# Deferred combination and split gate loads around the last expert groups of the MoE's second half, across the SP, PE, ACT and DVE queues

A Trainium2 kernel in raw Bass, reviewed for correctness before it was run.

## The reference

~~~python
import jax, jax.numpy as jnp
from jax import lax
import numpy as np
D_MODEL = 1024
BATCH = 1
SEQ = 256
DEPTH = 2
PLE_DIM = 256
SC_WIDTH = 512
SC_CONV = 3
GLA_HEADS = 4
GLA_DK = 64
GLA_DV = 128
GLA_GATE_RANK = 16
GLA_TAU = 16.0
GLA_CHUNK = 64
MLA_HEADS = 4
MLA_NOPE = 128
MLA_ROPE = 64
MLA_V = 128
MLA_Q_RANK = 256
MLA_KV_RANK = 128
ROPE_THETA = 10000.0
Q_BLOCK = 128
N_GROUPS = 8
EXPERTS_PER_GROUP = 8
N_EXPERTS = N_GROUPS * EXPERTS_PER_GROUP
TOP_K = 2
EXPERT_HIDDEN = 256
MOE_BLOCK = 128
DN_ALPHA = (2 * DEPTH) ** 0.25
DN_BETA = (8 * DEPTH) ** -0.25
LN_EPS = 1e-5
RMS_EPS = 1e-6
GLA_QK = GLA_HEADS * GLA_DK
GLA_VW = GLA_HEADS * GLA_DV
MLA_QK = MLA_NOPE + MLA_ROPE
MLA_VW = MLA_HEADS * MLA_V
IN_SPLIT_SIZES = (SC_WIDTH, SC_WIDTH, SC_WIDTH,
                  GLA_QK, GLA_QK, GLA_VW, GLA_GATE_RANK, GLA_VW,
                  MLA_Q_RANK, MLA_KV_RANK, MLA_ROPE,
                  D_MODEL, D_MODEL, D_MODEL)
IN_WIDTH = 3 * SC_WIDTH + 2 * GLA_QK + 2 * GLA_VW + GLA_GATE_RANK + MLA_Q_RANK + MLA_KV_RANK + MLA_ROPE + 3 * D_MODEL
BR_WIDTH = SC_WIDTH + GLA_VW + MLA_VW
kernel_name = "hybrid_conv_gla_mla_hmoe_deepnorm"
def _split_points():
    pts, acc = [], 0
    for s in IN_SPLIT_SIZES[:-1]:
        acc += s
        pts.append(acc)
    return pts
def layer_norm(x, g, b):
    xf = x.astype(jnp.float32)
    mu = jnp.mean(xf, axis=-1, keepdims=True)
    xc = xf - mu
    var = jnp.mean(xc * xc, axis=-1, keepdims=True)
    return (xc * lax.rsqrt(var + LN_EPS) * g + b).astype(x.dtype)
def rms_norm(x, g):
    xf = x.astype(jnp.float32)
    return (xf * lax.rsqrt(jnp.mean(xf * xf, axis=-1, keepdims=True) + RMS_EPS) * g).astype(x.dtype)
def rope_tables(positions, dim):
    inv = 1.0 / (ROPE_THETA ** (jnp.arange(0, dim, 2, dtype=jnp.float32) / dim))
    ang = positions.astype(jnp.float32)[..., None] * inv
    return jnp.cos(ang), jnp.sin(ang)
def apply_rope(x, cos, sin):
    xf = x.astype(jnp.float32)
    x1, x2 = jnp.split(xf, 2, axis=-1)
    c, s = cos[:, :, None, :], sin[:, :, None, :]
    return jnp.concatenate([x1 * c - x2 * s, x1 * s + x2 * c], axis=-1).astype(x.dtype)
def short_gated_conv(b_gate, c_gate, xv, w_conv):
    u = c_gate * xv
    y = lax.conv_general_dilated(u, w_conv[:, None, :].astype(u.dtype), window_strides=(1,),
                                 padding=[(SC_CONV - 1, 0)],
                                 dimension_numbers=('NWC', 'WIO', 'NWC'),
                                 feature_group_count=u.shape[-1])
    return b_gate * y
def gla_chunked(q, k, v, log_a, r, norm_g):
    B, S, _ = q.shape
    C, N, H = GLA_CHUNK, S // GLA_CHUNK, GLA_HEADS
    f32 = jnp.float32
    qf = q.astype(f32).reshape(B, N, C, H, GLA_DK) * (GLA_DK ** -0.5)
    kf = k.astype(f32).reshape(B, N, C, H, GLA_DK)
    vf = v.astype(f32).reshape(B, N, C, H, GLA_DV)
    g = log_a.astype(f32).reshape(B, N, C, H, GLA_DK)
    b = jnp.cumsum(g, axis=2)
    b_last = b[:, :, -1]
    q_e = qf * jnp.exp(b)
    k_e = kf * jnp.exp(-b)
    k_t = kf * jnp.exp(b_last[:, :, None] - b)
    causal = jnp.tril(jnp.ones((C, C), dtype=bool))
    a = jnp.einsum('bnihd,bnjhd->bnhij', q_e, k_e)
    a = jnp.where(causal, a, 0.0)
    o_intra = jnp.einsum('bnhij,bnjhe->bnihe', a, vf)
    kv = jnp.einsum('bnjhd,bnjhe->bnhde', k_t, vf)
    decay = jnp.exp(b_last)
    def step(state, inp):
        kv_n, d_n = inp
        return d_n[..., None] * state + kv_n, state
    _, s_prev = lax.scan(step, jnp.zeros((B, H, GLA_DK, GLA_DV), f32),
                         (jnp.moveaxis(kv, 1, 0), jnp.moveaxis(decay, 1, 0)))
    s_prev = jnp.moveaxis(s_prev, 0, 1)
    o_inter = jnp.einsum('bnihd,bnhde->bnihe', q_e, s_prev)
    o = (o_intra + o_inter).reshape(B, S, H, GLA_DV)
    o = rms_norm(o, norm_g) * jax.nn.silu(r.astype(f32).reshape(B, S, H, GLA_DV))
    return o.reshape(B, S, GLA_VW).astype(v.dtype)
def causal_block_attention(q, k, v):
    B, S, H, Dh = q.shape
    nqb = S // Q_BLOCK
    scale = Dh ** -0.5
    qb = jnp.moveaxis(q.reshape(B, nqb, Q_BLOCK, H, Dh), 1, 0)
    k_pos = jnp.arange(S)
    def one_block(args):
        q_blk, blk = args
        s = jnp.einsum('bqhd,bkhd->bhqk', q_blk, k, preferred_element_type=jnp.float32) * scale
        q_pos = blk * Q_BLOCK + jnp.arange(Q_BLOCK)
        s = jnp.where(k_pos[None, :] <= q_pos[:, None], s, -jnp.inf)
        pr = jax.nn.softmax(s, axis=-1)
        return jnp.einsum('bhqk,bkhd->bqhd', pr.astype(v.dtype), v)
    out = lax.map(one_block, (qb, jnp.arange(nqb)))
    return jnp.moveaxis(out, 0, 1).reshape(B, S, H, v.shape[-1])
def mla(c_q, c_kv, k_rope_raw, q_norm_g, kv_norm_g, w_uq, w_ukv, cos, sin):
    B, S, _ = c_q.shape
    H = MLA_HEADS
    q = (rms_norm(c_q, q_norm_g) @ w_uq).reshape(B, S, H, MLA_QK)
    q_nope, q_rope = q[..., :MLA_NOPE], q[..., MLA_NOPE:]
    kv = (rms_norm(c_kv, kv_norm_g) @ w_ukv).reshape(B, S, H, MLA_NOPE + MLA_V)
    k_nope, v = kv[..., :MLA_NOPE], kv[..., MLA_NOPE:]
    q_rope = apply_rope(q_rope, cos, sin)
    k_rope = apply_rope(k_rope_raw[:, :, None, :], cos, sin)
    q = jnp.concatenate([q_nope, q_rope], axis=-1)
    k = jnp.concatenate([k_nope, jnp.broadcast_to(k_rope, (B, S, H, MLA_ROPE))], axis=-1)
    return causal_block_attention(q, k, v).reshape(B, S, MLA_VW)
def hier_moe(x, w_grp, b_grp, w_exp, b_exp, w_gate, w_up, w_down):
    B, S, D = x.shape
    T = B * S
    xt = x.reshape(T, D)
    grp_logits = (xt @ w_grp).astype(jnp.float32) + b_grp
    grp_prob = jax.nn.softmax(grp_logits, axis=-1)
    g_top = jnp.argmax(grp_logits, axis=-1)
    p_g = jnp.take_along_axis(grp_prob, g_top[:, None], axis=1)[:, 0]
    exp_logits = jnp.einsum('td,dge->tge', xt, w_exp).astype(jnp.float32) + b_exp
    sel = jnp.take_along_axis(exp_logits, g_top[:, None, None], axis=1)[:, 0]
    top_vals, top_idx = lax.top_k(sel, TOP_K)
    weights = p_g[:, None] * jax.nn.softmax(top_vals, axis=-1)
    expert_id = g_top[:, None] * EXPERTS_PER_GROUP + top_idx
    A = T * TOP_K
    flat_e = expert_id.reshape(A).astype(jnp.int32)
    order = jnp.argsort(flat_e)
    sorted_e = flat_e[order]
    counts = jnp.zeros((N_EXPERTS,), jnp.int32).at[flat_e].add(1)
    padded = (counts + MOE_BLOCK - 1) // MOE_BLOCK * MOE_BLOCK
    pad_end = jnp.cumsum(padded)
    pad_start = pad_end - padded
    start = jnp.cumsum(counts) - counts
    dest = pad_start[sorted_e] + jnp.arange(A, dtype=jnp.int32) - start[sorted_e]
    nb = -(-A // MOE_BLOCK) + N_EXPERTS
    row_token = jnp.full((nb * MOE_BLOCK,), T, jnp.int32).at[dest].set((order // TOP_K).astype(jnp.int32))
    block_expert = jnp.minimum(jnp.searchsorted(pad_end, jnp.arange(nb) * MOE_BLOCK, side='right'),
                               N_EXPERTS - 1)
    x_pad = jnp.concatenate([xt, jnp.zeros((1, D), xt.dtype)], axis=0)
    def run_block(args):
        tok, e = args
        xb = x_pad[tok]
        h = jax.nn.silu(xb @ w_gate[e]) * (xb @ w_up[e])
        return h @ w_down[e]
    y_rows = lax.map(run_block, (row_token.reshape(nb, MOE_BLOCK), block_expert))
    y_rows = y_rows.reshape(nb * MOE_BLOCK, D)
    y_assign = jnp.zeros((A, D), y_rows.dtype).at[order].set(y_rows[dest])
    y = jnp.sum(y_assign.reshape(T, TOP_K, D).astype(jnp.float32) * weights[..., None], axis=1)
    return y.reshape(B, S, D).astype(x.dtype)
def setup_inputs(seed: int = 0) -> dict:
    key = jax.random.key(seed)
    ks = iter(jax.random.split(key, 32))
    f32 = jnp.float32
    def nrm(shape, fan_in, scale=1.0):
        return jax.random.normal(next(ks), shape, f32) * (scale * fan_in ** -0.5)
    def gain(shape):
        return 1.0 + 0.02 * jax.random.normal(next(ks), shape, f32)
    def bias(shape):
        return 0.01 * jax.random.normal(next(ks), shape, f32)
    L = DEPTH
    return {
        "x": jax.random.normal(next(ks), (BATCH, SEQ, D_MODEL), f32),
        "p": jax.random.normal(next(ks), (DEPTH, BATCH, SEQ, PLE_DIM), f32),
        "positions": jnp.broadcast_to(jnp.arange(SEQ, dtype=jnp.int32)[None, :], (BATCH, SEQ)),
        "ln0_g": gain((D_MODEL,)),
        "ln0_b": bias((D_MODEL,)),
        "w_in": nrm((L, D_MODEL, IN_WIDTH), D_MODEL),
        "w_conv": nrm((L, SC_CONV, SC_WIDTH), SC_CONV),
        "w_gla_gate": nrm((L, GLA_GATE_RANK, GLA_QK), GLA_GATE_RANK),
        "b_gla_gate": bias((L, GLA_QK)),
        "gla_norm_g": gain((L, GLA_DV)),
        "mla_q_norm_g": gain((L, MLA_Q_RANK)),
        "mla_kv_norm_g": gain((L, MLA_KV_RANK)),
        "w_uq": nrm((L, MLA_Q_RANK, MLA_HEADS * MLA_QK), MLA_Q_RANK),
        "w_ukv": nrm((L, MLA_KV_RANK, MLA_HEADS * (MLA_NOPE + MLA_V)), MLA_KV_RANK),
        "w_br": nrm((L, BR_WIDTH, D_MODEL), SC_WIDTH, DN_BETA),
        "w_o": nrm((L, D_MODEL, D_MODEL), D_MODEL, DN_BETA),
        "ln1_g": gain((L, D_MODEL)),
        "ln1_b": bias((L, D_MODEL)),
        "w_grp": nrm((L, D_MODEL, N_GROUPS), D_MODEL),
        "b_grp": bias((L, N_GROUPS)),
        "w_exp": nrm((L, D_MODEL, N_GROUPS, EXPERTS_PER_GROUP), D_MODEL),
        "b_exp": bias((L, N_GROUPS, EXPERTS_PER_GROUP)),
        "w_gate": nrm((L, N_EXPERTS, D_MODEL, EXPERT_HIDDEN), D_MODEL),
        "w_up": nrm((L, N_EXPERTS, D_MODEL, EXPERT_HIDDEN), D_MODEL, DN_BETA),
        "w_down": nrm((L, N_EXPERTS, EXPERT_HIDDEN, D_MODEL), EXPERT_HIDDEN, DN_BETA),
        "ln2_g": gain((L, D_MODEL)),
        "ln2_b": bias((L, D_MODEL)),
        "w_ple_gate": nrm((L, D_MODEL, D_MODEL), D_MODEL),
        "b_ple_gate": bias((L, D_MODEL)),
        "w_ple_up": nrm((L, PLE_DIM, D_MODEL), PLE_DIM, DN_BETA),
        "ln3_g": gain((L, D_MODEL)),
        "ln3_b": bias((L, D_MODEL)),
    }
def reference(x, p, positions, ln0_g, ln0_b, w_in, w_conv, w_gla_gate, b_gla_gate, gla_norm_g,
              mla_q_norm_g, mla_kv_norm_g, w_uq, w_ukv, w_br, w_o, ln1_g, ln1_b,
              w_grp, b_grp, w_exp, b_exp, w_gate, w_up, w_down, ln2_g, ln2_b,
              w_ple_gate, b_ple_gate, w_ple_up, ln3_g, ln3_b):
    cos, sin = rope_tables(positions, MLA_ROPE)
    split_pts = _split_points()
    x = layer_norm(x, ln0_g, ln0_b)
    for i in range(DEPTH):
        h = x @ w_in[i]
        (a_b, a_c, a_x, gq, gk, gv, g_lr, g_r, c_q, c_kv, k_rope,
         gt_a, gt_b, gt_c) = jnp.split(h, split_pts, axis=-1)
        y_a = short_gated_conv(a_b, a_c, a_x, w_conv[i])
        log_a = jax.nn.log_sigmoid((g_lr @ w_gla_gate[i]).astype(jnp.float32) + b_gla_gate[i]) / GLA_TAU
        y_b = gla_chunked(gq, gk, gv, log_a, g_r, gla_norm_g[i])
        y_c = mla(c_q, c_kv, k_rope, mla_q_norm_g[i], mla_kv_norm_g[i],
                  w_uq[i], w_ukv[i], cos, sin)
        wb = w_br[i]
        merged = (jax.nn.sigmoid(gt_a) * (y_a @ wb[:SC_WIDTH])
                  + jax.nn.sigmoid(gt_b) * (y_b @ wb[SC_WIDTH:SC_WIDTH + GLA_VW])
                  + jax.nn.sigmoid(gt_c) * (y_c @ wb[SC_WIDTH + GLA_VW:]))
        x = layer_norm(DN_ALPHA * x + merged @ w_o[i], ln1_g[i], ln1_b[i])
        y_m = hier_moe(x, w_grp[i], b_grp[i], w_exp[i], b_exp[i], w_gate[i], w_up[i], w_down[i])
        x = layer_norm(DN_ALPHA * x + y_m, ln2_g[i], ln2_b[i])
        ple = jax.nn.sigmoid(x @ w_ple_gate[i] + b_ple_gate[i]) * (p[i] @ w_ple_up[i])
        x = layer_norm(DN_ALPHA * x + ple, ln3_g[i], ln3_b[i])
    return x
_drawn_inputs = setup_inputs
def setup_inputs(seed=0):
    import zlib
    import numpy as np
    out = dict(_drawn_inputs(seed))
    spreads = {}
    factors = {'ln0_g': 2.693,
     'ln0_b': 5.462,
     'w_gla_gate': 6.818,
     'b_gla_gate': 39.297,
     'gla_norm_g': 8.0,
     'mla_q_norm_g': 8.0,
     'mla_kv_norm_g': 8.0,
     'ln1_b': 4.051,
     'b_grp': 8.0,
     'b_exp': 8.0,
     'ln2_b': 3.942,
     'b_ple_gate': 8.0,
     'ln3_b': 3.691}
    for name, (base, spread) in spreads.items():
        noise = np.random.default_rng([zlib.crc32(name.encode()), seed]).standard_normal(out[name].shape)
        drawn = base * np.exp(spread * noise) if base else spread * noise
        out[name] = __import__('jax').numpy.asarray(drawn.astype(out[name].dtype))
    for name, factor in factors.items():
        out[name] = (out[name] * factor).astype(out[name].dtype)
    return out
~~~

## The kernel before

This version passed the check below.

Parts that the change does not touch are left out, as marked.

~~~python
from contextlib import ExitStack
import numpy as np
import concourse.bass as bass
from concourse import mybir
F32 = mybir.dt.float32
I32 = mybir.dt.int32
U32 = mybir.dt.uint32
ALU = mybir.AluOpType
ACT = mybir.ActivationFunctionType
AX = mybir.AxisListType
D, SEQ, DEPTH, PLE = 1024, 256, 2, 256
T, K = SEQ // 128, D // 128
SC, GH, DK, DV, LR, CH = 512, 4, 64, 128, 16, 64
TAU = 16.0
OTHER_GROUP = -3.0e38
MH, NOPE, ROPE, MV, QR, KVR = 4, 128, 64, 128, 256, 128
NG, EPG, NE, HID = 8, 8, 64, 256
ALPHA = float((2 * DEPTH) ** 0.25)
LN_EPS, RMS_EPS = 1e-5, 1e-6
SCALE = float((NOPE + ROPE) ** -0.5)
NLG = NG + NE
C_B, C_C, C_X = 0, SC, 2 * SC
C_QK = 3 * SC
C_V = C_QK + 2 * GH * DK
C_LR = C_V + GH * DV
C_R = C_LR + LR
C_LAT = C_R + GH * DV
LAT = QR + KVR + ROPE
C_GATE = C_LAT + LAT
RING = 12
SLOT = 2048
GROUPS = NE // 4
OVER = 16
ALLG = GROUPS + OVER // 4
ROUND = 2
JOBS = ["xT0_lo", "xT0_hi", "lat", "xT1_lo", "xT1_hi", "grP", "glr", "vecT", "gqk", "z", "latT", "krT", "gvQ",
        "gvR", "qn", "qr", "kn", "vv", "ktT", "ab", "qrT", "AT", "sc0", "kv0", "kv2", "sc1", "cxP", "cxQ", "pT0", "pT1",
        "glao", "uT", "yc", "none", "none"]
DVE_STEPS = ["xs_rv_ready", "first_r", "ws_rv_ready", "vg_ready", "rs_ready", "xs_cx_ready", "ws_cx_ready", "t2_cx_ready",
             "t4_cx_ready", "u_ready", "asg0_ready", "x1_half", "gmax_ready", "dtop_ready", "asg_ready"]
BRANCHES = ("a", "c", "b")
BROW = {"a": 0, "b": 1, "c": 2}
# ... lines 43 to 51 left out
JOBS_OF = [len([j for j in JOBS[p::4] if j != "none"]) for p in range(4)]
UNITS = ["lat0", "lat1", "gr0", "gr1", "gqk0", "gqk1", "gv0", "gv1", "uq", "ukv", "ab0", "ab1", "ac0", "ac1",
# ... lines 54 to 58 left out
MOE_UNITS = ALLG * 12
TAIL = ["p", "pup", "pgw00", "pgw01", "pgw10", "pgw11", "bple", "ln2", "ln3"]
TAIL0 = MOE0 + MOE_UNITS
PER_LAYER = TAIL0 + len(TAIL)
OVERG = OVER // 4
MID = GROUPS // 2
LAST_DOWN = range(MOE0 + 12 * (ALLG - 1) + 8, MOE0 + 12 * ALLG)
SIG, MERGED, EARLY, LATE, XSLOT = RING + 1, RING, RING + 2, RING + 8, RING + 9
SLOTS = RING + 10
def split_runs(slots):
    runs, n = [], 0
    for end in (4, 8):
        while n < end:
            m, step = n + 1, None
            while m < end and (slots[m] < RING) == (slots[n] < RING):
                d = slots[m] - slots[m - 1]
                if d <= 0 or step not in (None, d):
                    break
                step, m = d, m + 1
            runs.append((n, m))
            n = m
# ... lines 80 to 125 left out
PLAN = plan()
SMALL_LOADS = 17
IDLE = {"first LayerNorm": 2, "first x": 1, "first xT": 0, "router": 0, "second LayerNorm": 6, "last hidden": 4, "last weights": 1, "last down": 1}
ROUND_LINKS, OVER_LINKS, TABLE_LINKS = 0, 0, 15
PAIRS = (MID - 2) // 2
def build(nc, a):
    ctx = ExitStack()
    with ctx:
        def sb(name, shape, dt=F32):
            return ctx.enter_context(nc.sbuf_tensor(name, shape, dt))
        def sem(name):
            return ctx.enter_context(nc.semaphore(name))
# ... lines 138 to 168 left out
        NS = 19592
        S = sb("scratch", [128, NS])
# ... lines 171 to 257 left out
        NR = 4 * (ALLG + 1)
# ... lines 259 to 286 left out
        ps = ctx.enter_context(nc.psum_tensor("ps", [128, 8, 512], F32))
# ... lines 288 to 327 left out
        ht_full, ht_ready = sem("ht_full"), sem("ht_ready")
        y_low, y_full, y_ready, y_high = sem("y_low_full"), sem("y_full"), sem("y_ready"), sem("y_high")
        combined, last_parts = sem("combined"), sem("last_down_third_quarter")
        last_quarter, low_combined = sem("last_down_quarter"), sem("low_combined")
        out_done = sem("out_done")
# ... lines 333 to 376 left out
        def run_ap(slots):
            step = slots[1] - slots[0] if len(slots) > 1 else 1
            if slots[0] < RING:
                return ring[:, slots[0]:slots[-1] + 1:step, :]
            o = RING
            return v2(slot0, 9, SLOT)[:, slots[0] - o:slots[-1] - o + 1:step, :]
        def double_ap(L, s, n):
            i = PLAN[L]["slots"][MOE0 + 12 * s + n]
# ... lines 385 to 422 left out
        def _(sp):
# ... lines 424 to 426 left out
            def wait_slot(q, L):
                slot, prev = PLAN[L]["slots"][q], PLAN[L]["prev"][q]
                if prev is not None:
                    sp.wait_ge(ring_free, prev + 1)
                elif slot == XSLOT:
# ... lines 432 to 471 left out
            for L in range(DEPTH):
                for q, name in enumerate(UNITS):
# ... lines 474 to 493 left out
                    elif name == "ln1":
                        issue(q, L, a["ln1"][L:L + 1, :, :].rearrange("l g d -> l (g d)")
                              .to_broadcast([128, 2 * D]), slot_ap(PLAN[L]["slots"][q]))
                def load(s, n, count, experts, arrived, step=None, skipped=0):
                    q, w = MOE0 + 12 * s + n, (a["w_gate"], a["w_up"])[n // 4]
                    if loaded_singly(s, n) and PLAN[L]["prev"][q] is None:
                        wait_slot(q, L)
                    else:
                        last_reader = max(PLAN[L]["prev"][q:q + count]) + 1 - skipped
                        sp.wait_ge(ring_free, last_reader if step is None else step + last_reader)
                    alone(sp)
                    src = w[bass.ds(experts[n % 4], count), :, :].rearrange("e (p k) n -> p e (k n)", k=K)
                    sp.dma_start(run_ap(PLAN[L]["slots"][q:q + count]), src).then_inc(arrived[leader_of(L, s, n)], 16)
                def load_down(s, n, count, experts, arrived, step=None, skipped=0):
                    q, n0 = MOE0 + 12 * s + n, run_of(L, s, n)[0]
                    if loaded_singly(s, n) and PLAN[L]["prev"][q] is None:
                        wait_slot(q, L)
                    else:
                        written = slice(q, q + 1) if step is None and count == 1 else slice(q - n + n0, q - n + n0 + 2)
                        last_reader = max(PLAN[L]["prev"][written]) + 1 - skipped
                        sp.wait_ge(ring_free, last_reader if step is None else step + last_reader)
                    alone(sp)
                    if step is not None and count == 1:
                        half_rows = slice(64 * (n % 2), 64 * (n % 2) + 64)
                        src = a["w_down"][bass.ds(experts[n % 4], 1), :, :].rearrange("e (p c) n -> (e p) (c n)", c=4)
# ... lines 519 to 525 left out
                    sp.dma_start(dst, src).then_inc(arrived[leader_of(L, s, n)], 16)
                def load_part(m, part, g=None, skipped=0):
                    s = m if m < MID else m + OVERG
                    if g is None:
# ... lines 530 to 553 left out
                GATE, UP, GATE_UP, DOWN_LO, DOWN_HI = range(4), range(4, 8), range(8), range(8, 10), range(10, 12)
                def load_pairs(m, first=0):
                    with sp.Fori(first, PAIRS) as g:
                        for uu in range(2):
                            load_part(m + uu, GATE_UP, g)
                            load_part(m + uu - 1, DOWN_HI, g)
                            load_part(m + uu, DOWN_LO, g)
                load_part(0, (0, 1, 2, 3, 4, 5, 6, 10, 11, 8, 9, 7))
                load_part(1, GATE_UP)
                load_part(1, DOWN_LO)
                load_gate_by_halves(2)
                load_part(2, UP)
                load_part(1, DOWN_HI)
                load_part(2, DOWN_LO)
                load_part(3, GATE_UP)
                load_part(2, DOWN_HI)
                load_part(3, DOWN_LO)
                load_pairs(2, 1)
                once(sp, "over_ready", L)
                alone(sp)
                n_over = sp.value_load(oe[0:1, OVER:OVER + 1], min_val=0, max_val=OVER)
                with sp.If(n_over > 0):
                    load_part(MID - 1, DOWN_HI)
                    once(sp, "table_ready", L)
                    alone(sp)
                    with sp.Fori(0, OVERG // 2) as g:
                        for uu in range(2):
                            es = [sp.value_load(oe[0:1, bass.ds(g * 8 + (4 * uu + j), 1)], min_val=0, max_val=NE - 1)
                                  for j in range(4)]
                            for n in range(12):
                                (load if n < 8 else load_down)(MID + uu, n, 1, [e + L * NE for e in es], over_landed, g * 24)
                    load_part(MID, GATE_UP)
                with sp.Else():
                    load_part(MID, GATE_UP, None, 12 * OVERG)
                    load_part(MID - 1, DOWN_HI)
                    sp.sem_inc(ring_free, 12 * OVERG)
                    for q in range(MOE0 + 12 * MID, MOE0 + 12 * (MID + OVERG)):
                        sp.sem_inc(over_landed[leader_of(L, *divmod(q - MOE0, 12))], 16)
                load_part(MID, DOWN_LO)
                load_pairs(MID + 1)
                load_part(GROUPS - 1, GATE)
                load_part(GROUPS - 2, DOWN_HI)
                load_part(GROUPS - 1, UP)
                for c, o, size in ((0, 0, D), (1, 0, 512), (1, 512, 512)):
                    for n in (0, 2):
                        if c == 0:
                            for q in LAST_DOWN[n:n + 2]:
                                wait_slot(q, L)
                        e = L * NE + 4 * (GROUPS - 1) + n
                        src = a["w_down"][e:e + 2, :, :].rearrange("e (p c) n -> p e (c n)", c=2)
                        dst = double_ap(L, ALLG - 1, 8 + n).rearrange("p (e n) -> p e n", e=2)
                        part = slice(D * c + o, D * c + o + size)
                        sp.dma_start(dst[:, :, part], src[:, :, part]).then_inc(
                            landed[leader_of(L, ALLG - 1, 8 + n)] if c == 0 else (last_quarter if o else last_parts), 16)
                for i, name in enumerate(TAIL):
                    q = TAIL0 + i
                    if name in ("ln2", "ln3"):
                        issue(q, L, a[name][L:L + 1, :, :].rearrange("l g d -> l (g d)")
                              .to_broadcast([128, 2 * D]), slot_ap(PLAN[L]["slots"][q]))
                    elif name == "p":
                        rows_unit(q, L, a["p"], 0, T, 0, PLE)
                    elif name == "pup":
                        rows_unit(q, L, a["w_ple_up"], 0, 2, 0, D)
                    elif name.startswith("pgw"):
                        rows_unit(q, L, a["w_ple_gate"], 512 * int(name[4]), 4, 512 * int(name[3]), 512)
                    elif name == "bple":
                        issue(q, L, a["b_ple_gate"][L:L + 1, :].to_broadcast([128, D]),
                              slot_ap(PLAN[L]["slots"][q])[:, 0:D])
            for t in range(T):
                for n in range(2):
                    sp.wait_ge(out_half, 2 * t + n + 1)
                    sp.dma_start(a["out"][0, 128 * t:128 * t + 128, 512 * n:512 * n + 512],
                                 x[:, t, 512 * n:512 * n + 512]).then_inc(out_done, 16)
            sp.wait_ge(out_done, 16 * 2 * T)
# ... lines 628 to 684 left out
        def _(pe):
# ... lines 686 to 734 left out
            def product(out, lhsT, rhs, more=False, signal=None):
                last = lhsT.shape[1] - 1
                for k in range(last + 1):
                    ins = mm(out, lhsT[:, k, :], rhs[:, k, :], start=(k == 0 and not more), stop=(k == last),
                             skip_group_check=True)
                    if k == 0:
                        flush(ins)
                if signal is not None:
                    ins.then_inc(signal, 1)
                return ins
# ... lines 745 to 769 left out
            def tm_quarter(name, unit_names, lhsT, L, t, n, between=None):
                start_job(name, L)
                for k in range(K):
# ... lines 773 to 778 left out
                    if k == 0:
                        flush(ins)
                    if between is not None and k in between:
                        between[k]()
                end_job(name, ins)
# ... lines 784 to 791 left out
            for L in range(DEPTH):
# ... lines 793 to 1049 left out
                def branch(n, b, last):
# ... lines 1051 to 1063 left out
                    product(half(f"br_{b}0", 1), ys[1], t2_branch, False, branch_full)
                    if not last:
                        first_quarter()
                    start_job(f"br_{b}1", L)
# ... lines 1068 to 1231 left out
                begin_acc(1, 1).then_inc(ev["acc_begun"], 1)
                def slot_of(s, n, arrived, count, step):
                    q = MOE0 + 12 * s + n
                    n0, n1 = run_of(L, s, n)
                    if n == n0:
                        turn = 16 * PLAN[L][count][q]
                        each = 16 * (n1 - n0 if count == "over" else 1) * (1 if n < 10 else 2)
                        pe.wait_ge(arrived[leader_of(L, s, n)], turn if isinstance(step, int) else step * each + turn)
                    return slot_ap(PLAN[L]["slots"][q])
                def gather(c, pb):
# ... lines 1242 to 1249 left out
                def gather_taken(c):
                    pe.wait_ge(xg_a, c)
                    pe.wait_ge(xg_d, c)
                def gate_up(s, arrived, count, step=0, first=False, between=None, taken=None):
                    for i in range(2):
                        w = [slot_of(s, 4 * i + j, arrived, count, step).rearrange("p (k n) -> p k n", k=K)
                             for j in range(4)]
                        for k in range(K):
                            if taken is not None and i == 0 and k % 4 == 0:
                                pe.wait_ge(xg_a if k == 0 else xg_d, taken)
                            for j in range(4):
# ... lines 1261 to 1263 left out
                                if (s, i, k, j) == (0, 0, 3, 3):
                                    ins.then_inc(half_gate, 1)
                                if i == 0 and k == 0 and j == 0 and not first:
                                    ins.then_inc(ring_free, 2)
                                if i == 1 and k == K - 1 and j == 2:
                                    ins.then_inc(ring_free, 3)
                        if i == 0:
                            ins.then_inc(ring_free, 4)
                            if between is not None:
                                between()
                    ins.then_inc(h_full, 1)
                def hidden_transposes(c, parted=False):
                    pe.wait_ge(h_ready, c)
                    if not parted:
                        alone(pe)
                    for cc in range(0 if parted else 4):
# ... lines 1280 to 1289 left out
                def weight_transposes(c, pb):
# ... lines 1291 to 1294 left out
                    ins.then_inc(pwt_full, 1)
                def down(s, arrived, count, step=0, parted=False):
                    if parted:
                        slots = [PLAN[L]["slots"][q] for q in LAST_DOWN]
                        w = [slot_ap(slot).rearrange("p (c n) -> p c n", c=2) for slot in slots]
                        order = [(n, cc) for cc in range(2) for n in range(2)]
                    else:
                        for n0 in (8, 10):
                            slot_of(s, n0, arrived, count, step)
                        alone(pe)
                        pairs = [double_ap(L, s, n0).rearrange("p (c n) -> p c n", c=4) for n0 in (8, 10)]
# ... lines 1306 to 1334 left out
                def combination(t, n):
                    return mm(half(f"acc{t}", n), PwT[:, 128 * t:128 * t + 128], ysb[:, n * 512:n * 512 + 512],
                              start=False, stop=True, skip_group_check=True)
                def combine(c, alone_behind=False):
                    pe.wait_ge(y_ready, c)
                    pe.wait_ge(pwt_ready, c)
                    for t in range(T):
                        for n in range(2):
                            if t == 0 and n == 1:
                                pe.wait_ge(y_high, c)
                            ins = combination(t, n)
                            if alone_behind and t == 0 and n == 0:
                                ins.then_inc(ring_free, 2)
                    ins.then_inc(combined, 1)
                def last_combine(c):
                    pe.wait_ge(y_ready, c)
                    pe.wait_ge(pwt_ready, c)
                    combination(0, 0).then_inc(ring_free, 1)
                    combination(1, 0).then_inc(low_combined, 1)
                    p_transposes()
                    pe.wait_ge(y_high, c)
                    end_job("acc0", combination(0, 1))
                    end_job("acc1", combination(1, 1))
                def p_transposes():
                    start_job("pTr", L)
                    wait_unit(pe, "p", L)
                    pin = unit("p", L)[:, 0:T * PLE].rearrange("p (t n) -> p t n", t=T)
                    for i in range(2):
                        for t in range(T):
                            o = i * SEQ + t * 128
                            ins = pe.transpose(pair("pTr")[:, o:o + 128], pin[:, t, i * 128:i * 128 + 128], ident[:, :])
                    end_job("pTr", ins)
                def section(s0, ends):
                    c0 = L * ALLG + s0
                    first = s0 == 0
                    def turn(uu, c, step, last=False):
                        gather(c + 2, (uu + 1) % 2)
                        hidden_transposes(c + 1)
                        gather_taken(c + 2)
                        if uu == 1:
                            pe.wait_ge(early_gate, 16 * sum(run[0] < 4 for layer in PLAN[:L + 1] for run in layer["runs"][0]))
                        weight_transposes(c + 1, uu % 2)
                        down(s0 + uu, landed, "land", step)
                        if last:
                            def between():
                                combine(c + 1)
                            gate_up(s0 + uu + 1, landed, "land", step, between=between)
                        else:
                            gate_up(s0 + uu + 1, landed, "land", step)
                            combine(c + 1)
                    if first:
                        gather_of_second_tile(c0 + 1)
                        wait_read(pe, "rank", L)
                    else:
                        gather(c0 + 1, 0)
                    gate_up(s0, landed, "land", first=True, taken=c0 + 1)
                    with pe.Fori(0, PAIRS) as g:
                        for uu in range(2):
                            turn(uu, g * 2 + (c0 + uu), g)
                    turn(MID - 2, c0 + MID - 2, 0, ends)
                    idle = ps[:, 0, 0:128].rearrange("p (a n) -> p a n", a=1)
                    keep_clock(idle, IDLE["last hidden"] if ends else 0)
                    hidden_transposes(c0 + MID, ends)
                    keep_clock(idle, IDLE["last weights"] if ends else 0)
                    weight_transposes(c0 + MID, 1)
                    keep_clock(idle, IDLE["last down"] if ends else 0)
                    down(s0 + MID - 1, landed, "land", parted=ends)
                    if ends:
                        last_combine(c0 + MID)
                    else:
                        combine(c0 + MID, True)
                section(0, False)
                once(pe, "over_ready", L)
                alone(pe)
                n_over = pe.value_load(oe[0:1, OVER:OVER + 1], min_val=0, max_val=OVER)
                with pe.If(n_over > 0):
                    with pe.Fori(0, OVERG // 2) as g:
                        for uu in range(2):
                            c = g * 2 + (L * ALLG + MID + uu + 1)
                            gather(c, 0)
                            gather_taken(c)
                            gate_up(MID + uu, over_landed, "over", g, first=True)
                            hidden_transposes(c)
                            weight_transposes(c, 0)
                            down(MID + uu, over_landed, "over", g)
                            combine(c, True)
                with pe.Else():
                    pe.drain()
                    for sm in (gathered_low, gathered, pwt_full, h_full, ht_full, y_low, y_full, combined):
                        pe.sem_inc(sm, OVERG)
                section(MID + OVERG, True)
# ... lines 1426 to 1467 left out
        def _(act):
# ... lines 1469 to 1502 left out
            for L in range(DEPTH):
# ... lines 1504 to 1593 left out
                wait_read(act, "logit0", L)
                act.copy(pair("logit0"), unit("ln1", L)[:, 0:D]).then_inc(gain_ready, 1)
                mixed_copy(1, 0)
                act.wait_ge(x1T_low, 2 * L + 1)
                act.copy(x1T_of[1][:, 4:6, :], half("x1T1_hi", 0)[:, 0:256].rearrange("p (k n) -> p k n", k=2)).then_inc(x1T_low, 1)
                copy_out("x1T1_hi", L, x1T_of[1][:, 6:8, :], half("x1T1_hi", 1)[:, 256:512].rearrange("p (k n) -> p k n", k=2))
                act.wait_ge(second_logits, L + 1)
                once(act, "x1_half", L)
                permuted(1, 0, 64)
                act.wait_ge(xfinal, xT_turn(L, 1, 1))
                permuted(1, 64, 128).then_inc(ev["xp_ready"], 1)
                once(act, "gmax_ready", L)
                link(act.mul(rt[:, :, 16:17], rt[:, :, 0:1], -1.0))
                for t in range(T):
                    ins = act.activation(rt[:, t, 40:48], lg[:, t, 0:NG], ACT.Exp, bias=rt[:, t, 16:17],
                                         accum_out=rt[:, t, 17:18])
                ins.then_inc(ev["gexp_ready"], 1)
                once(act, "dtop_ready", L)
                link(act.mul(rt[:, :, 18:19], rt[:, :, 8:9], -1.0))
                for t in range(T):
                    ins = act.activation(rt[:, t, 19:20], rt[:, t, 9:10], ACT.Exp, bias=rt[:, t, 18:19])
                ins.then_inc(ev["etop_ready"], 1)
                def take_gather(c):
                    act.wait_ge(gathered_low, c)
                    act.copy(xgT[:, 0:4, :].rearrange("p k n -> p (k n)"), ps[:, 0, :]).then_inc(xg_a, 1)
                def take_silu(c):
                    act.wait_ge(h_full, c)
                    act.activation(silu, ps[:, 2, 0:256], ACT.Silu).then_inc(silu_ready, 1)
                def take_hidden(c):
                    act.wait_ge(ht_full, c)
                    act.copy(hT.rearrange("p c n -> p (c n)"), ps[:, 3, 0:256]).then_inc(ht_ready, 1)
                def take_down(c):
                    act.wait_ge(y_low, c)
                    act.copy(ysb[:, 0:512], ps[:, 0, :]).then_inc(y_ready, 1)
                def section(s0):
                    c0 = L * ALLG + s0
                    take_gather(c0 + 1)
                    with act.Fori(0, MID - 1) as g:
                        take_silu(g + (c0 + 1))
                        take_gather(g + (c0 + 2))
                        take_hidden(g + (c0 + 1))
                        take_down(g + (c0 + 1))
                    take_silu(c0 + MID)
                    take_hidden(c0 + MID)
                    take_down(c0 + MID)
                section(0)
                once(act, "over_ready", L)
                alone(act)
                n_over = act.value_load(oe[0:1, OVER:OVER + 1], min_val=0, max_val=OVER)
                with act.If(n_over > 0):
                    with act.Fori(0, OVERG) as g:
                        c = g + (L * ALLG + MID + 1)
                        take_gather(c)
                        take_silu(c)
                        take_hidden(c)
                        take_down(c)
                with act.Else():
                    act.drain()
                    for sm in (xg_a, silu_ready, ht_ready, y_ready):
                        act.sem_inc(sm, OVERG)
                section(MID + OVERG)
                copy_out("pTr", L, pT.rearrange("p a n -> p (a n)"), pair("pTr")[:, 0:512])
                copy_out("pu0", L, pus[:, 0, :, :].rearrange("p t n -> p (t n)"), pair("pu0"))
                xT_low("x2T", L, 0, vecT[:, 33:49])
                copy_out("pu1", L, pus[:, 1, :, :].rearrange("p t n -> p (t n)"), pair("pu1"))
                xT_low("x2T", L, 1, vecT[:, 33:49])
                for t in range(T):
                    for n in range(2):
                        if (t, n) == (1, 1) and L + 1 < DEPTH:
                            xT_low("xT", L + 1, 0, lnT)
                        if (t, n) == (1, 1) and L + 1 == DEPTH:
                            act.wait_ge(last_half, 1)
                            act.activation(pgs[:, 1, 1, 0:256], pgs[:, 1, 1, 0:256], ACT.Sigmoid).then_inc(pgs_sig, 1)
                            wait_read(act, "pg11", L)
# ... lines 1668 to 1675 left out
        def _(dve):
# ... lines 1677 to 1747 left out
            for L in range(DEPTH):
# ... lines 1749 to 2059 left out
                def branch_out(n, b):
# ... lines 2061 to 2086 left out
                    link(dve.tensor_tensor(branch_u, branch_u, pb, ALU.add))
                    if not last:
                        weight_sum(n + 1, BRANCHES[n + 1], n)
                    arrived(3)
# ... lines 2091 to 2099 left out
                    if n == 0:
                        weight_sum(n + 1, BRANCHES[n + 1], 1)
                    if not last:
                        dve.wait_ge(sig_ready, 2 * g + 2)
                        merge(0, 0, pa, f"br_{b}0")
# ... lines 2105 to 2308 left out
                link(dve.tensor_tensor(wx[:, :, 0:NE], wx[:, :, 0:NE], PwT[:, 0:128].rearrange("p (t e) -> p t e", t=2), ALU.add))
                weigh_P(slice(0, 4), 0)
                def table():
                    i16 = iota[:, 0:OVER].unsqueeze(2).to_broadcast([128, OVER, NE])
                    def over_e(ap):
                        return ap.unsqueeze(1).to_broadcast([128, OVER, NE])
                    link(dve.tensor_tensor_scan(cum, ones[:, 0:NE], nov, 0.0, ALU.mult, ALU.add))
                    link(dve.tensor_tensor(big[0], over_e(cum), i16, ALU.is_le))
                    dve.tensor_reduce(ov[:, 0, :], big[0], AX.X, ALU.add)
                    link(dve.tensor_tensor(big[1], big[0], over_e(nov), ALU.mult))
                    link(dve.tensor_reduce(ov[:, 1, :], big[1], AX.X, ALU.add))
                    link(dve.tensor_tensor(ov[:, 2, :], iota[:, 0:OVER], ov[:, 1, :], ALU.subtract))
                    link(dve.tensor_scalar(ov[:, 2, :], ov[:, 2, :], 1.0, 32.0, ALU.add, ALU.mult))
                    signal("table_ready", dve.tensor_scalar(oe[:, 0:OVER], ov[:, 0, :], float(NE - 1), None, ALU.min))
                    link(dve.tensor_tensor(big[0], over_e(iota[:, :]),
                                           ov[:, 0, :].unsqueeze(2).to_broadcast([128, OVER, NE]), ALU.is_equal))
                    for t in range(T):
                        link(dve.tensor_tensor(big[1], big[0], over_e(rankx[:, t, 0:NE]), ALU.mult))
                        link(dve.tensor_reduce(rankx[:, t, NE:NE + OVER], big[1], AX.X, ALU.add))
                        dve.tensor_tensor(rankx[:, t, NE:NE + OVER], rankx[:, t, NE:NE + OVER], ov[:, 2, :],
                                          ALU.subtract)
                        link(dve.tensor_tensor(big[1], big[0], over_e(wx[:, t, 0:NE]), ALU.mult))
                        link(dve.tensor_reduce(wx[:, t, NE:NE + OVER], big[1], AX.X, ALU.add))
                def take_gather(c):
                    dve.wait_ge(gathered, c)
                    dve.tensor_copy(xgT[:, 4:8, :].rearrange("p k n -> p (k n)"), ps[:, 1, :]).then_inc(xg_d, 1)
                def take_hidden(c, parted=False):
                    dve.wait_ge(silu_ready, c)
                    h, n = (hperm, 2) if parted else (hquarter, 4)
                    dve.tensor_tensor(h.rearrange("p c q -> p q c"), silu.rearrange("p (q c) -> p q c", c=n),
                                      ps[:, 2, 256:512].rearrange("p (q c) -> p q c", c=n), ALU.mult).then_inc(h_ready, 1)
                def take_PwT(c):
                    dve.wait_ge(pwt_full, c)
                    dve.tensor_copy(PwT, ps[:, 3, 256:512]).then_inc(pwt_ready, 1)
                def take_down(c, parted=False):
                    dve.wait_ge(y_full, c)
                    if parted:
                        dve.tensor_copy(ysb[:, 512:1024], ps[:, 1, :]).then_inc(y_high, 1)
                    else:
                        dve.tensor_copy(ysb[0:64, 512:1024], ps[64:128, 1, :])
                        dve.tensor_copy(ysb[64:128, 512:1024], ps[0:64, 1, :]).then_inc(y_high, 1)
                def count_overfull():
                    link(dve.tensor_scalar(nov, cnt, 32.0, None, ALU.is_gt))
                    for m in range(2, 8):
                        link(dve.scalar_tensor_tensor(nov, cnt, 32.0 * m, nov, ALU.is_gt, ALU.add))
                    link(dve.tensor_reduce(cum[:, 0:1], nov, AX.X, ALU.add))
                    signal("over_ready", dve.tensor_copy(oe[:, OVER:OVER + 1], cum[:, 0:1]))
                def section(s0, m0):
                    c0 = L * ALLG + s0
                    take_gather(c0 + 1)
                    build_P(slice(4 * m0 + 4, 4 * m0 + 8), 1, c0 + 2)
                    weigh_P(slice(4 * m0 + 4, 4 * m0 + 8), 1)
                    if m0 == 0:
                        count_overfull()
                    begun = ch.base + ch.c
                    alone(dve)
                    with dve.Fori(0, PAIRS) as g:
                        ch.base, ch.c = g * ROUND_LINKS + begun, 0
                        for uu in range(ROUND):
                            c = g * ROUND + (c0 + uu + 1)
                            take_hidden(c)
                            take_gather(c + 1)
                            take_PwT(c)
                            take_down(c)
                            build_P(bass.ds(g * (4 * ROUND) + 4 * (m0 + uu + 2), 4), uu, c + 2)
                            weigh_P(bass.ds(g * (4 * ROUND) + 4 * (m0 + uu + 2), 4), uu)
                        assert ch.c == ROUND_LINKS
                    ch.base, ch.c = begun + PAIRS * ROUND_LINKS, 0
                    take_hidden(c0 + MID - 1)
                    take_gather(c0 + MID)
                    take_PwT(c0 + MID - 1)
                    take_down(c0 + MID - 1)
                    take_hidden(c0 + MID, s0 > 0)
                    take_PwT(c0 + MID)
                    take_down(c0 + MID, s0 > 0)
                section(0, 0)
                start = ch.base + ch.c
                n_over = dve.value_load(oe[0:1, OVER:OVER + 1], min_val=0, max_val=OVER)
                with dve.If(n_over > 0):
                    ch.base, ch.c = start, 0
                    dve.wait_ge(combined, L * (ALLG - 1) + MID)
                    table()
                    alone(dve)
                    assert ch.c == TABLE_LINKS
                    with dve.Fori(0, OVERG) as g:
                        ch.base, ch.c = g * OVER_LINKS + (start + TABLE_LINKS), 0
                        c = g + (L * ALLG + MID + 1)
                        build_P(bass.ds(g * 4 + NE, 4), 0, c)
                        weigh_P(bass.ds(g * 4 + NE, 4), 0)
                        take_gather(c)
                        take_hidden(c)
                        take_PwT(c)
                        take_down(c)
                        assert ch.c == OVER_LINKS
                with dve.Else():
                    dve.drain()
                    for sm, n in ((P_ready, 1), (weights_ready, 1), (xg_d, 1), (pwt_ready, 1), (y_high, 1), (h_ready, 1)):
                        dve.sem_inc(sm, n * OVERG)
                    dve.sem_inc(dve_chain, TABLE_LINKS)
                    dve.sem_inc(ev["table_ready"], 1)
                ch.base, ch.c = start + TABLE_LINKS + OVERG * OVER_LINKS, 0
                build_P(slice(4 * MID, 4 * MID + 4), 0, L * ALLG + MID + OVERG + 1)
# ... lines 2411 to 2494 left out
def kernel(**inputs):
    import concourse.bacc as bacc
    from concourse.bass_utils import run_bass_kernel_spmd
    arr = {k: np.ascontiguousarray(v) for k, v in inputs.items()}
# ... lines 2499 to 2512 left out
    aps = {n: nc.dram_tensor(f"in_{n}", v.shape, mybir.dt.from_np(v.dtype), kind="ExternalInput").ap()
           for n, v in lay.items()}
    aps["out"] = nc.dram_tensor("out", (1, SEQ, D), F32, kind="ExternalOutput").ap()
# ... lines 2516 to 2519 left out
~~~

## The change

The change fills PE wait time near the end of the second MoE section. The combination of the third-last group is moved behind the next group's down product and placed between the two halves of the last gate/up product. The last two rounds of the PE loop are unrolled for this. ACT and DVE wait for the delayed combination before they overwrite `ysb` and `PwT`, and PE waits for the y copies before it reuses PSUM banks 0 and 1. On the load queue, half of the last group's gate weights now go behind the previous group's remaining down weights, so that the down product can start sooner.

~~~diff
--- before.py
+++ after.py
@@ -590,10 +590,11 @@
                     for q in range(MOE0 + 12 * MID, MOE0 + 12 * (MID + OVERG)):
                         sp.sem_inc(over_landed[leader_of(L, *divmod(q - MOE0, 12))], 16)
                 load_part(MID, DOWN_LO)
                 load_pairs(MID + 1)
-                load_part(GROUPS - 1, GATE)
+                load_part(GROUPS - 1, GATE[0:2])
                 load_part(GROUPS - 2, DOWN_HI)
+                load_part(GROUPS - 1, GATE[2:4])
                 load_part(GROUPS - 1, UP)
                 for c, o, size in ((0, 0, D), (1, 0, 512), (1, 512, 512)):
                     for n in (0, 2):
                         if c == 0:
@@ -1366,9 +1367,12 @@
                     end_job("pTr", ins)
                 def section(s0, ends):
                     c0 = L * ALLG + s0
                     first = s0 == 0
-                    def turn(uu, c, step, last=False):
+                    def turn(uu, c, step, last=False, behind=False):
+                        if last:
+                            pe.wait_ge(y_ready, c)
+                            pe.wait_ge(y_high, c)
                         gather(c + 2, (uu + 1) % 2)
                         hidden_transposes(c + 1)
                         gather_taken(c + 2)
                         if uu == 1:
@@ -1376,22 +1380,27 @@
                         weight_transposes(c + 1, uu % 2)
                         down(s0 + uu, landed, "land", step)
                         if last:
                             def between():
-                                combine(c + 1)
+                                combine(c)
                             gate_up(s0 + uu + 1, landed, "land", step, between=between)
+                            combine(c + 1)
                         else:
                             gate_up(s0 + uu + 1, landed, "land", step)
-                            combine(c + 1)
+                            if not behind:
+                                combine(c + 1)
                     if first:
                         gather_of_second_tile(c0 + 1)
                         wait_read(pe, "rank", L)
                     else:
                         gather(c0 + 1, 0)
                     gate_up(s0, landed, "land", first=True, taken=c0 + 1)
-                    with pe.Fori(0, PAIRS) as g:
+                    with pe.Fori(0, PAIRS - 1 if ends else PAIRS) as g:
                         for uu in range(2):
                             turn(uu, g * 2 + (c0 + uu), g)
+                    if ends:
+                        turn(MID - 4, c0 + MID - 4, 0)
+                        turn(MID - 3, c0 + MID - 3, 0, behind=True)
                     turn(MID - 2, c0 + MID - 2, 0, ends)
                     idle = ps[:, 0, 0:128].rearrange("p (a n) -> p a n", a=1)
                     keep_clock(idle, IDLE["last hidden"] if ends else 0)
                     hidden_transposes(c0 + MID, ends)
@@ -1621,19 +1630,26 @@
                     act.activation(silu, ps[:, 2, 0:256], ACT.Silu).then_inc(silu_ready, 1)
                 def take_hidden(c):
                     act.wait_ge(ht_full, c)
                     act.copy(hT.rearrange("p c n -> p (c n)"), ps[:, 3, 0:256]).then_inc(ht_ready, 1)
-                def take_down(c):
+                def take_down(c, behind=False):
                     act.wait_ge(y_low, c)
+                    if behind:
+                        act.wait_ge(combined, c - 1)
                     act.copy(ysb[:, 0:512], ps[:, 0, :]).then_inc(y_ready, 1)
                 def section(s0):
                     c0 = L * ALLG + s0
                     take_gather(c0 + 1)
-                    with act.Fori(0, MID - 1) as g:
+                    with act.Fori(0, MID - 2 if s0 else MID - 1) as g:
                         take_silu(g + (c0 + 1))
                         take_gather(g + (c0 + 2))
                         take_hidden(g + (c0 + 1))
                         take_down(g + (c0 + 1))
+                    if s0:
+                        take_silu(c0 + MID - 1)
+                        take_gather(c0 + MID)
+                        take_hidden(c0 + MID - 1)
+                        take_down(c0 + MID - 1, True)
                     take_silu(c0 + MID)
                     take_hidden(c0 + MID)
                     take_down(c0 + MID)
                 section(0)
@@ -2336,10 +2352,12 @@
                     dve.wait_ge(silu_ready, c)
                     h, n = (hperm, 2) if parted else (hquarter, 4)
                     dve.tensor_tensor(h.rearrange("p c q -> p q c"), silu.rearrange("p (q c) -> p q c", c=n),
                                       ps[:, 2, 256:512].rearrange("p (q c) -> p q c", c=n), ALU.mult).then_inc(h_ready, 1)
-                def take_PwT(c):
+                def take_PwT(c, behind=False):
                     dve.wait_ge(pwt_full, c)
+                    if behind:
+                        dve.wait_ge(combined, c - 1)
                     dve.tensor_copy(PwT, ps[:, 3, 256:512]).then_inc(pwt_ready, 1)
                 def take_down(c, parted=False):
                     dve.wait_ge(y_full, c)
                     if parted:
@@ -2375,9 +2393,9 @@
                         assert ch.c == ROUND_LINKS
                     ch.base, ch.c = begun + PAIRS * ROUND_LINKS, 0
                     take_hidden(c0 + MID - 1)
                     take_gather(c0 + MID)
-                    take_PwT(c0 + MID - 1)
+                    take_PwT(c0 + MID - 1, s0 > 0)
                     take_down(c0 + MID - 1)
                     take_hidden(c0 + MID, s0 > 0)
                     take_PwT(c0 + MID)
                     take_down(c0 + MID, s0 > 0)
~~~

## The check

The check is the build for the chip, then a run in the instruction-level simulator with its race detector on. The run must end, and the outputs must be finite and agree with the reference within bounds. The ways it can end:

A. it passes
B. a data race: two accesses to the same memory (SBUF, PSUM or DRAM) that nothing orders, a PSUM bank conflict among them
C. a semaphore race: a wait that different increments can meet, or an increment or clear that is not ordered with a wait and can change what the wait sees
D. deadlock or hang: instructions wait on each other for ever, whether the build finds the cycle, the simulator stops, or the run times out
E. NaN or inf turns up in an output or on the way
F. wrong values: finite, but they differ from the reference by more than the check allows
G. a read of memory that was never written or still holds another tile's data, or an access out of bounds
H. the build refuses the kernel: no space, an operand or instruction that the hardware rules do not allow, or a check of the builder such as low-precision accumulation
I. the chip stops the program with an error

## The review, before the run

Constants: `GROUPS`=16, `MID`=8, `OVERG`=4, `ALLG`=20, `PAIRS`=3. In the second section s0=12 and c0=20L+12.

**PE order at the end.**
- Turn c0+5 (`behind=True`) runs gather(c0+7), down for y(c0+6) and gate_up, with no combine.
- The last turn waits for y(c0+6), then runs gather(c0+8), the transposes and down for y(c0+7). It then runs gate_up with `combine(c0+6)` in the middle, and `combine(c0+7)` after it.

**PSUM banks 0 and 1.** Gather(c0+8) overwrites y(c0+6). `pe.wait_ge(y_ready, c)` and `pe.wait_ge(y_high, c)` with c=c0+6 now do what the skipped combine did. Safe.

**Bank 3.** The transposes for c0+7 must follow DVE's copy of `PwT`(c0+6). That copy precedes the y_high(c0+6) copy in DVE order, and `h_ready` comes later still. Safe.

**`ysb` and `PwT`.** Down(c0+7) now finishes before combine(c0+6) has read the old data, so both buffers need a guard.
- ACT's `act.wait_ge(combined, c - 1)` protects the low half of `ysb`.
- DVE's wait in `take_PwT` protects `PwT`. The following `take_down` on DVE inherits it for the high half.
- For c0+8, PE issues the transposes and down after combine(c0+7), so no further guard is needed.

The placement is right. The value waited for needs counting.

**Count of `combined`.** Apart from the PE's `Else` branch, only `combine` increments it, once per call. `last_combine` signals `ring_free`, `low_combined` and two job ends, and never `combined`.
- First section: 7 turns plus `combine(c0 + MID, True)`, which is 8.
- Overflow: 4, either from the loop or from `pe.sem_inc(sm, OVERG)`.
- Second section: 7 turns.

That is 19 per layer, while c, `y_ready` and `pwt_ready` advance by 20. The old code knows this: `dve.wait_ge(combined, L * (ALLG - 1) + MID)`.

**The new waits use c−1, with c on the scale of 20 per layer.**
- L=0: c=19 and the wait is for 18. combine(18) is the 18th increment. Correct.
- L=1: c=39 and the wait is for 38. combine(38), the one intended, is increment 19+18=37. Increment 38 comes from combine(39).

In layer 1, ACT's `take_down(39, True)` stops at combined ≥ 38. DVE's `take_PwT(39, True)` stops at the same value. PE finishes combine(38), leaving 37, completes gate_up and enters combine(39). There it executes `pe.wait_ge(y_ready, 39)` and `pe.wait_ge(pwt_ready, 39)`. ACT and DVE would supply those, but both wait for combine(39). The cycle closes in both branches of the overflow test, because each adds four. A correct wait would be `c - 1 - L`. These two waits deserve the least trust.

**Other checks.**
- ACT trips: 6 in the loop (c0+1 to c0+6), then c0+7 and c0+8 written out. The count is unchanged.
- PE trips: 2×2 in the loop, then c0+4, c0+5 and c0+6. The `uu` parity for P buffers holds with 4 and 5.
- The `early_gate` wait is skipped at uu=5, but it was already met at uu=1.
- In the second section `ring_free` increments come from gate_up, `hidden_transposes`, down and `last_combine`, so their order is kept.
- Static `slot_of` turns for groups s0+5 and s0+6 rely on PLAN values that are not shown. The static path is already used at `MID - 2`.
- `GATE[0:2]` and `GATE[2:4]` give each unit once. If the gate run had four slots, the result would depend on hidden lines of `load_part`. This is a small doubt. DOWN_HI of group 14 does not depend on the moved gates, so the reorder itself cannot block.
- No operand, shape or numeric changes. The accumulation order in the acc banks is still by group.

Layer 0 should run clean, and the stop comes near the end of layer 1's MoE.

A 3%, B 3%, C 2%, D 89%, E 0%, F 1%, G 1%, H 1%, I 0%.

Forecast: D

## The result

The version deadlocked.

~~~text
DeadlockException: Deadlock detected!
simulate(): machine quiescent with 33 timeline(s) still parked — deadlock:
  core 0 I-10020: parked on DeviceAcquire { device: Engine { engine: Pool, component: WAIT_STAGE }, role: OTHER, parts: DeviceParts { mask: 65535, mode: 0 } }
  core 0 I-1698: parked on SemWait { wait: SyncWait { sync_type: semaphore, id: 224, ant_name: Some("out_half"), wait_mode: sem_ge_imm, wait_value: Some(1), wait_reg: None }, receive_overhead_ns: 0 }
  core 0 I-1832: parked on SemWait { wait: SyncWait { sync_type: semaphore, id: 227, ant_name: Some("power_in"), wait_mode: sem_ge_imm, wait_value: Some(11), wait_reg: None }, receive_overhead_ns: 35 }
  core 0 I-1834: parked on DeviceAcquire { device: Engine { engine: Pool, component: WAIT_STAGE }, role: OTHER, parts: DeviceParts { mask: 65535, mode: 0 } }
  core 0 I-1836: parked on DeviceAcquire { device: Engine { engine: Pool, component: WAIT_STAGE }, role: OTHER, parts: DeviceParts { mask: 65535, mode: 0 } }
  core 0 I-1838: parked on DeviceAcquire { device: Engine { engine: Pool, component: WAIT_STAGE }, role: OTHER, parts: DeviceParts { mask: 65535, mode: 0 } }
  core 0 I-1840: parked on DeviceAcquire { device: Engine { engine: Pool, component: WAIT_STAGE }, role: OTHER, parts: DeviceParts { mask: 65535, mode: 0 } }
  core 0 I-1842: parked on DeviceAcquire { device: Engine { engine: Pool, component: WAIT_STAGE }, role: OTHER, parts: DeviceParts { mask: 65535, mode: 0 } }
  core 0 I-1844: parked on DeviceAcquire { device: Engine { engine: Pool, component: WAIT_STAGE }, role: OTHER, parts: DeviceParts { mask: 65535, mode: 0 } }
  core 0 I-1846: parked on DeviceAcquire { device: Engine { engine: Pool, component: WAIT_STAGE }, role: OTHER, parts: DeviceParts { mask: 65535, mode: 0 } }
  core 0 I-7005: parked on SemWait { wait: SyncWait { sync_type: semaphore, id: 216, ant_name: Some("y_ready"), wait_mode: sem_ge_imm, wait_value: Some(39), wait_reg: None }, receive_overhead_ns: 12 }
  core 0 I-7674: parked on SemWait { wait: SyncWait { sync_type: semaphore, id: 218, ant_name: Some("combined"), wait_mode: sem_ge_imm, wait_value: Some(38), wait_reg: None }, receive_overhead_ns: 8 }
  core 0 I-7676: parked on DeviceAcquire { device: Engine { engine: Activation, component: WAIT_STAGE }, role: OTHER, parts: DeviceParts { mask: 65535, mode: 0 } }
  core 0 I-7678: parked on DeviceAcquire { device: Engine { engine: Activation, component: WAIT_STAGE }, role: OTHER, parts: DeviceParts { mask: 65535, mode: 0 } }
[cut]
~~~

## The repair

A later version passed the same check. Against the failing version:

~~~diff
--- before.py
+++ after.py
@@ -1628,19 +1628,19 @@
                 def take_silu(c):
                     act.wait_ge(h_full, c)
                     act.activation(silu, ps[:, 2, 0:256], ACT.Silu).then_inc(silu_ready, 1)
                 def take_hidden(c):
                     act.wait_ge(ht_full, c)
                     act.copy(hT.rearrange("p c n -> p (c n)"), ps[:, 3, 0:256]).then_inc(ht_ready, 1)
                 def take_down(c, behind=False):
                     act.wait_ge(y_low, c)
                     if behind:
-                        act.wait_ge(combined, c - 1)
+                        act.wait_ge(combined, c - 1 - L)
                     act.copy(ysb[:, 0:512], ps[:, 0, :]).then_inc(y_ready, 1)
                 def section(s0):
                     c0 = L * ALLG + s0
                     take_gather(c0 + 1)
                     with act.Fori(0, MID - 2 if s0 else MID - 1) as g:
                         take_silu(g + (c0 + 1))
                         take_gather(g + (c0 + 2))
                         take_hidden(g + (c0 + 1))
                         take_down(g + (c0 + 1))
@@ -2350,19 +2350,19 @@
                     dve.tensor_copy(xgT[:, 4:8, :].rearrange("p k n -> p (k n)"), ps[:, 1, :]).then_inc(xg_d, 1)
                 def take_hidden(c, parted=False):
                     dve.wait_ge(silu_ready, c)
                     h, n = (hperm, 2) if parted else (hquarter, 4)
                     dve.tensor_tensor(h.rearrange("p c q -> p q c"), silu.rearrange("p (q c) -> p q c", c=n),
                                       ps[:, 2, 256:512].rearrange("p (q c) -> p q c", c=n), ALU.mult).then_inc(h_ready, 1)
                 def take_PwT(c, behind=False):
                     dve.wait_ge(pwt_full, c)
                     if behind:
-                        dve.wait_ge(combined, c - 1)
+                        dve.wait_ge(combined, c - 1 - L)
                     dve.tensor_copy(PwT, ps[:, 3, 256:512]).then_inc(pwt_ready, 1)
                 def take_down(c, parted=False):
                     dve.wait_ge(y_full, c)
                     if parted:
                         dve.tensor_copy(ysb[:, 512:1024], ps[:, 1, :]).then_inc(y_high, 1)
                     else:
                         dve.tensor_copy(ysb[0:64, 512:1024], ps[64:128, 1, :])
                         dve.tensor_copy(ysb[64:128, 512:1024], ps[0:64, 1, :]).then_inc(y_high, 1)
                 def count_overfull():
~~~

## Which parts matter

Each of these was run through the same check:

- only the part of the repair at lines 1637 to 1637 (from `act.wait_ge(combined, c - 1)`) of the failing version: deadlocked, as before
- only the part of the repair at lines 2359 to 2359 (from `dve.wait_ge(combined, c - 1)`) of the failing version: deadlocked, as before

## Why

The fault is the value in two new waits, `act.wait_ge(combined, c - 1)` and `dve.wait_ge(combined, c - 1)`. Their `c` counts groups, 20 per layer (`ALLG`). The semaphore `combined` gains only 19 per layer.

**Count of `combined`.** In the lines printed, only the end of `combine` (`ins.then_inc(combined, 1)`) and the PE's `Else` branch raise it.
- The first section gives 3×2 loop turns, one last turn and `combine(c0 + MID, True)`, which is 8.
- The overflow part gives 4, from its loop or from `pe.sem_inc(sm, OVERG)`.
- The second section gives 7. Its eighth group goes through `last_combine`, which signals `ring_free`, `low_combined` and three job ends (one of them inside `p_transposes`), and never `combined`.

The total is 19. The DVE's older wait, `dve.wait_ge(combined, L * (ALLG - 1) + MID)`, already uses that scale.

**Layer 0.** c0 = 12. The waits are reached with c = 19 and ask for 18. `combine(18)` is the 18th increment, so they pass.

**Layer 1.** c0 = 32 and c = 39, so they ask for 38. The combination meant is `combine(38)`, which is increment 19 + 18 = 37. Increment 38 is made by `combine(39)`.

**Order in the code.**
- In its last turn the PE runs the down product of group 39 and then the gate and up products, with `combine(38)` in `between`. Then comes `combine(39)`, which starts with `pe.wait_ge(y_ready, c)` and `pe.wait_ge(pwt_ready, c)`.
- The ACT runs `take_down(39, True)`: the wait on `y_low`, the wait for `combined` at 38, and then the copy that raises `y_ready` to 39.
- The DVE runs `take_PwT(39, True)`: the wait on `pwt_full`, the wait for `combined` at 38, and then the copy that raises `pwt_ready` to 39.

So the PE waits inside `combine(39)` for copies that stand behind a wait for `combine(39)` to end. The message shows two sides of this: I-7005 parked on `y_ready` at 39, and I-7674 parked on `combined` at 38. The entries after I-7674 are parked at the Activation wait stage, which fits the ACT. No wait of the DVE appears before the list is cut.

**The repair.** Both lines become `c - 1 - L`. In layer 1 that is 37, the increment of `combine(38)`, which is the last reader of the old `ysb` and `PwT`. Layer 0 is unchanged. This cures the fault, because the wait now names exactly the event that the overwrite needs.

Each line repaired alone still deadlocked, so both are needed. By the code, with only the ACT line repaired the PE passes `y_ready` and stops at `pwt_ready`. With only the DVE line repaired it stops at `y_ready`. The messages of those two runs are not printed.

**What has nothing to do with it.** The repair leaves alone the split `GATE` loads, the unrolled PE turns, the new `y_ready` and `y_high` waits on the PE, and the shortened ACT loop. The later version passed with all of them. The parked wait on `out_half` at 1 matches the load queue's first output store, `sp.wait_ge(out_half, 2 * t + n + 1)`; the lines that raise `out_half`, and the wait on `power_in`, are not printed. Since the two repaired waits suffice, both are most likely consequences.

Not settled: which branch of the overflow test was taken. The count is the same either way.

## On a chip

A chip would hang in the same way, because engines there run their own streams and meet only through semaphores, and this cycle holds whatever the timing. The Trainium skill, "Debugging Trainium Hangs", names an unsatisfiable set of semaphore waits as a cause of a kernel hang, and the run would end as an execute timeout. This rests on that page and the count in the code; it was not run on a chip.

## The review in hindsight

The review was right in letter and cause. The step that decided it was to count increments of `combined` apart from the group number: "That is 19 per layer, while c, `y_ready` and `pwt_ready` advance by 20." It got there by reading `last_combine` and noting that it never signals `combined`. It confirmed the scale with the older wait `dve.wait_ge(combined, L * (ALLG - 1) + MID)`.

It then put numbers in for both layers. That mattered, because layer 0 alone gives a correct wait. It first judged the placement of the guards sound and then distrusted only their value, which matches the repair. It named the values 38 and 39 that the message shows, and its proposed value, `c - 1 - L`, is the one used by the version that passed. The small doubt about the split `GATE` loads was closed by that run as well. No flaw bears on the forecast; its "two job ends" leaves out the one inside `p_transposes`, which does not change the count of `combined`.

## What to carry to other kernels

When a new wait reuses an existing semaphore, count every increment of that semaphore over all layers, branches and special last cases, and do not assume that it follows the loop's own counter. Evaluate the wait for the second layer too: an offset that grows by one per layer is invisible in the first. Look for older waits on the same semaphore, since their arithmetic can show the true scale. When two engines guard buffers of one consumer, both waits must be right; here repairing either alone still deadlocked.
